# A change to a kernel

A Trainium2 kernel in Tile. Each change is traced through the code before it is run; then its result is given, and at the end why.

## The inputs

From the reference program:

~~~python
D_MODEL = 1024
BATCH = 1
SEQ = 512
DEPTH = 2
N_A = DEPTH // 2
N_B = DEPTH - N_A
POOL_WINDOWS = (2, 4, 8, 16)
POOL_GROUPS = len(POOL_WINDOWS)
GC = D_MODEL // POOL_GROUPS
N_HEADS = 16
HEAD_DIM = D_MODEL // N_HEADS
D_FF = 4 * D_MODEL
Q_BLOCK = 128
EPS = 1e-6
kernel_name = "yoco_pool_stickbreak_trunk"
_drawn_inputs = setup_inputs
def setup_inputs(seed: int = 0) -> dict:
    key = jax.random.key(seed)
    ks = jax.random.split(key, 16)
    D, HD = D_MODEL, N_HEADS * HEAD_DIM
    nrm = lambda k, shape, fan_in: jax.random.normal(k, shape, jnp.float32) * (fan_in ** -0.5)
    gain = lambda k, shape: 1.0 + 0.05 * jax.random.normal(k, shape, jnp.float32)
    return {
        "x": jax.random.normal(ks[0], (BATCH, SEQ, D), jnp.float32),
        "pool_w": nrm(ks[1], (N_A, POOL_GROUPS, GC, GC), GC),
        "pool_scale": 0.5 + jax.random.uniform(ks[2], (N_A, D), jnp.float32),
        "w_q": nrm(ks[3], (N_B, D, HD), D),
        "w_kv": nrm(ks[4], (D, 2 * HD), D),
        "kv_norm_g": gain(ks[5], (D,)),
        "w_o": nrm(ks[6], (N_B, HD, D), HD),
        "w_up": nrm(ks[7], (DEPTH, D, D_FF), D),
        "w_down": nrm(ks[8], (DEPTH, D_FF, D), D_FF),
        "mix_pre_g": gain(ks[9], (DEPTH, D)),
        "mix_post_g": gain(ks[10], (DEPTH, D)),
        "mlp_pre_g": gain(ks[11], (DEPTH, D)),
        "mlp_post_g": gain(ks[12], (DEPTH, D)),
    }
def setup_inputs(seed=0):
    import zlib
    import numpy as np
    out = dict(_drawn_inputs(seed))
    spreads = {}
    factors = {}
    for name, (base, spread) in spreads.items():
        noise = np.random.default_rng([zlib.crc32(name.encode()), seed]).standard_normal(out[name].shape)
        drawn = base * np.exp(spread * noise) if base else spread * noise
        out[name] = __import__('jax').numpy.asarray(drawn.astype(out[name].dtype))
    for name, factor in factors.items():
        out[name] = (out[name] * factor).astype(out[name].dtype)
    return out
~~~

## The kernel

This version passes the check below. Parts that the changes do not touch are left out, as marked.

~~~python
from contextlib import ExitStack, nullcontext
from functools import partial
import numpy as np
import concourse.bass as bass
import concourse.tile as tile
from concourse import mybir
from concourse._compat import with_exitstack
F32 = mybir.dt.float32
F32R = mybir.dt.float32r
ACT = mybir.ActivationFunctionType
ALU = mybir.AluOpType
P = 128
D = 1024
S = 512
T = S // P
KC = D // P
FF = 4096
NJ = FF // P
GRP = 4
GROUPS = (2, 3, 3, 3, 3)
MOST = max(GROUPS)
HEADS = 16
HD = 64
PAIRS = HEADS // 2
WINDOWS = (2, 4, 8, 16)
EPS = 1e-6
TS = [slice(t * P, (t + 1) * P) for t in range(T)]
NS = [slice(0, 512), slice(512, 1024)]
SEG = {3: (0, 512), 2: (512, 384), 1: (896, 256), 0: (1152, 128)}
NSEG = 1280
MIX_ORDER = [
    (w[0], [int(c) for c in w[1:]])
    for w in """z9 q0 S0 C0 r0 b0 z1 P00 P01 S1 L01 c00 L02 L00 q1 L03 r1 b1 M00 C1 L13 P10 P11 c01 q2 L10 q4 L12 r2 L11 c11
    b2 r4 M01 b4 s00 s01 e0 P20 q3 E0 g01 P40 c10 P21 g00 r3 A0 c40 b3 h0 l0 M11 M10 w0 v0 s11 s10 P30 N00
    P31 c20 c30 g11 c21 e1 M30 T00 E1 g10 A1 h1 M21 w1 l1 N01 s30 v1 T01 N11 H00 T11 N10 c31 T10 X00 s21 H01
    H10 M31 g30 X01 H11 g21 X11 s31 M20 X10 U0 h2 s20 U1 e3 g31 E3 A3 e2 w3 h3 g20 v3 E2 l2 N30 T30 A2 w2 U2
    l3 v2 N31 N20 T31 T20 N21 H30 H31 X30 H20 T21 X31 U3 H21 X20 X21""".split()
]
ATT_ORDER = [
    (w[0], int(w[1:2] or 0), [int(c) for c in w[2:]])
    for w in """V00 W K0 V01 N2 V02 N3 V03 J0 Q0 W V10 V11 S0 W J1 Q1 T00 T01 V13 S1 V12 A0 J2 W T10 W Q2 W W T11 A1
    S2 O00 O03 O01 J3 T21 Q3 O02 T20 S3 J4 A2 Q4 W V20 T30 S4 V21 W W J5 T31 Q5 A3 T40 W V23 T41
    V22 S5 A4 W J6 Q6 T51 T50 V30 S6 A5 J7 Q7 T60 T61 V31 S7 W W V33 V32 A6 O10 O11 T70 T71
    O12 A7 O13 E2""".split()
]
EDGE, REST, BORDER = 30, 114, 46
R_SCALE, R_MIX_POST0, R_MLP_PRE0, R_MLP_POST0, R_MIX_POST1, R_MLP_PRE1, R_MLP_POST1 = range(7)
C_MIX_PRE0, C_KV, C_MIX_PRE1 = range(3)
@with_exitstack
def trunk(ctx, tc, x, consts, gcol, grow, pw, wup, wdn, wq, wk, wv, wo, out):
    nc = tc.nc
    pool = lambda name, bufs=1, **kw: ctx.enter_context(tc.tile_pool(name=name, bufs=bufs, **kw))
    keep = pool("keep")
    work = pool("work")
    wts = pool("wts")
    psum = pool("psum", 8, space=bass.MemoryType.PSUM)
    dram = pool("dram", space=bass.MemoryType.DRAM)
    uid = [0]
    def name(s):
        uid[0] += 1
        return f"{s}{uid[0]}"
    def ps():
        return psum.tile([P, 512], F32, tag="ps", name=name("ps"))
    xt = [keep.tile([P, D + 2], F32, tag=f"x{t}", name=f"x{t}") for t in range(T)]
    ident = keep.tile([P, P], F32, tag="ident", name="ident")
    gc = keep.tile([P, 3 * KC + 32], F32, tag="gc", name="gc")[:, : 3 * KC]
# ... lines 67 to 69 left out
    mhalf = keep.tile([P, 1], F32, tag="mhalf", name="mhalf")
    nc.vector.memset(mhalf, -0.5)
    xn3 = work.tile([P, 3, D], F32, tag="xn3", name="xn3")
    turn = [0]
    def xn_tile():
        turn[0] += 1
        return xn3[:, turn[0] % 3]
    def spare_tile():
        return work.tile([P, D], F32, tag="spare", name=name("spare"))
    def gain_row(r, t=None):
        t = work.tile([P, D], F32, tag="grow", name=name("grow")) if t is None else t
        nc.sync.dma_start(t, grow[r : r + 1, :].broadcast_to((P, D)))
        return t
    behind, latest = {}, {}
    def weight(src, tiles, scaled=None):
        raw = wts.tile([P, D], F32, tag="raw", bufs=2, name=name("raw"))
        nc.sync.dma_start(raw, src)
        def later(engine):
            return tc.issue_after(behind[engine].ins) if engine in behind else nullcontext()
# ... lines 89 to 91 left out
        hi, lo = tiles
# ... lines 93 to 96 left out
        return hi, lo
    def gains(lo, n):
        def scaled(raw):
            for k in range(n):
                c = raw[:, k * D // n : (k + 1) * D // n]
                nc.scalar.mul(c, c, gc[:, lo + k : lo + k + 1])
        return scaled
    gate, queue, made, ahead, dn_pool, att_pool = [False], [], {}, 4, [None], [None]
    def want(key, src, scaled=None):
        queue.append((key, src, scaled))
    def place(k):
        if k[0] == "dn":
            return dn_pool[0].pop(0)
        if k == ("o", 6):
            both = att_pool[0].tile([P, 2, D], F32R, tag="v", bufs=2, name=name("w"))
        elif k == ("o", 7):
            return [att_pool[0].tile([P, NSEG], F32R, tag="w", bufs=2, name=name(x))[:, :D] for x in "hl"]
        else:
            count[0] += 1
            fourth = k[0] in "vkqo" and count[0] % 4 == 0 or k[0] == "up" and k[2] == GRP - 1
            both = wts.tile([P, 2, D], F32R, tag="wx" if fourth else "w", bufs=1 if fourth else 3, name=name("w"))
        return [both[:, 0], both[:, 1]]
    apart, here, kept, going = [], [], {}, []
    def keep_parts(k, hi, lo):
        kept[k] = dram.tile([2, P, D], F32, tag=f"kept{len(kept)}", name=name("kept"))
        for n, t in enumerate((hi.bitcast(F32), lo)):
            latest["sp"] = nc.sync.dma_start(kept[k][n], t)
    def split_here():
        if going and going[0][3] is not None:
            k, _, raw, hi = going.pop(0)
            keep_parts(k, hi, raw)
        if going:
            x = going[-1]
            raw, hi = x[2], xn3[:, len(here) % 3].bitcast(F32R)
            x[3] = hi
            nc.scalar.copy(hi, raw)
            nc.vector.tensor_tensor(out=raw, in0=raw, in1=hi.bitcast(F32), op=ALU.subtract)
        if here:
            k, src, _ = here.pop(0)
            n = len(here) % 4
            if n < 2:
                raw = wts.tile([P, D], F32, tag="raw", bufs=2, name=name("raw"))
            else:
                raw = spare_tile() if n == 2 else work.tile([P, D], F32, tag="grow", name=name("apart"))
            nc.sync.dma_start(raw, src)
            going.append([k, 0, raw, None])
    def split_apart(mp):
        if going and going[0][1] == 3:
            k, _, raw, hi, _ = going.pop(0)
            keep_parts(k, hi, raw)
        if apart:
            k, src, scaled = apart.pop(0)
            n = len(apart) % 5
            if n < 3:
                raw = mp.tile([P, D], F32, tag="apart", bufs=3, name=name("apart"))
            else:
                raw = spare_tile() if n == 3 else work.tile([P, D], F32, tag="grow", name=name("apart"))
            with tc.issue_after(latest["sp"].ins) if "sp" in latest else nullcontext():
                nc.sync.dma_start(raw, src)
            going.append([k, 0, raw, None, scaled])
        for x in going:
            k, n, raw, hi, scaled = x
            if n == 1:
                if scaled is not None:
                    scaled(raw)
            elif n == 2:
                hi = x[3] = apart_hi[0][:, len(kept) % 2]
                nc.scalar.copy(hi, raw)
                nc.vector.tensor_tensor(out=raw, in0=raw, in1=hi.bitcast(F32), op=ALU.subtract)
            x[1] += 1
    count, apart_hi = [0], [None]
    def make():
        k, src, scaled = queue.pop(0)
        if k in kept:
            made[k] = place(k)
            for n, t in enumerate(made[k]):
                latest["sp"] = nc.sync.dma_start(t.bitcast(F32), kept[k][n])
            return
        made[k] = weight(src, place(k), scaled)
    def fill(n=1):
        if gate[0]:
            behind.update(latest)
        for _ in range(n):
            if queue and len(made) < ahead and (queue[0][0][0] != "dn" or dn_pool[0]):
                make()
    def get(key):
        while key not in made:
            make()
        return made.pop(key)
    for l in range(2):
        if l == 1:
            n = len(queue)
            for what, i, part in ATT_ORDER:
                if what == "V" and 0 in part:
                    for h in range(2):
                        want(("v", i, h), wv[i, h], gains(C_KV * KC + 4 * h, 4))
                elif what == "J":
                    want(("k", i), wk[i], gains(C_KV * KC, KC))
                elif what == "Q":
                    want(("q", i), wq[i], gains(C_MIX_PRE1 * KC, KC))
                elif what == "O" and 0 in part or what == "E":
                    for c in range(2 * i, 2 * i + (2 if what == "O" else 4)):
                        want(("o", c), wo[c])
            apart.extend(x for x in queue[n:] if x[0][0] != "o")
            here.extend(x for x in queue[n:] if x[0][0] == "o")
            here.extend((("up", 1, j), wup[1, j], None) for j in range(4))
            queue[n - GRP : n + GRP] = queue[n : n + GRP] + queue[n - GRP : n]
        for j in range(NJ):
            want(("up", l, j), wup[l, j])
        for j in range(NJ - GRP, NJ):
            want(("dn", l, j), wdn[l, j])
    def split(src, hi, lo):
        latest["act"] = nc.scalar.copy(hi, src)
        latest["dve"] = nc.vector.tensor_tensor(out=lo, in0=src, in1=hi.bitcast(F32), op=ALU.subtract)
    def square_sum(src, junk, st, col):
        latest["act"] = nc.scalar.activation(junk, src, ACT.Square, scale=D**-0.5, accum_out=st[:, col : col + 1])
    def both_sums(st, col):
        total = st[:, col + 2 : col + 3]
        latest["dve"] = nc.vector.tensor_scalar(
            out=total, in0=st[:, col : col + 1], scalar1=st[:, col + 1 : col + 2],
            scalar2=EPS, op0=ALU.add, op1=ALU.add,
        )
        return total
    def rstd(st, col, total=None):
        total = both_sums(st, col) if total is None else total
        r = st[:, col + 3 : col + 4]
        latest["pool"] = nc.gpsimd.tensor_tensor(out=r, in0=total, in1=mhalf, op=ALU.pow)
        return r
    def in_turn(w, n):
        return w.rearrange("p (g j i) -> p g i j", j=2, i=n // 2)
    def in_order(w, n):
        return w.rearrange("p (g i j) -> p g j i", j=2, i=n // 2)
    def split_up(w, n):
        return w.rearrange("p (g j i) -> p g j i", j=2, i=n // 2)
    def by_twos(w, cut):
        half = w[:, NS[cut.start // 512]].rearrange("p (j i) -> p i j", j=2)
        lo = cut.start % 512 // 2
        return half[:, lo : lo + (cut.stop - cut.start) // 2]
    def mm3(dst, ah, al, bh, bl, start, stop):
        nc.tensor.matmul(dst, ah, bh, start=start, stop=False)
        nc.tensor.matmul(dst, ah, bl, start=False, stop=False)
        nc.tensor.matmul(dst, al, bh, start=False, stop=stop)
    xnh = keep.tile([P, KC, S], F32R, tag="xnh", name="xnh")
    xnl = keep.tile([P, KC, S], F32R, tag="xnl", name="xnl")
    early = []
    class Update:
        def __init__(self, t, gpost, scaled, gpre=None, final=False, beside=None):
            self.t, self.gpost, self.scaled, self.beside = t, gpost, scaled, beside
            self.gpre, self.final = gpre, final
            self.xn = xn_tile()
            self.st = keep.tile([P, 8], F32, tag=f"stat{t}", bufs=4, name=name("stat"))
            self.cuts, self.sums, self.total = NS, NS, None
            if final and t == T - 1:
                self.cuts = self.sums = [NS[0], slice(512, 768), slice(768, 1024)]
        def square(self, n, y, on):
            cut, st = self.cuts[n], self.st
            if n < 2:
                square_sum(y, self.xn[:, cut], st, n)
            else:
                so_far, self.total = both_sums(st, 0), st[:, 4:5]
                latest["dve"] = nc.vector.tensor_tensor_reduce(
                    out=self.xn[:, cut], in0=y, in1=y, scale=1.0 / D, scalar=so_far,
                    op0=ALU.mult, op1=ALU.add, accum_out=self.total,
                )
            with tc.issue_after(latest["dve"].ins) if n == 2 else nullcontext():
                on.tensor_tensor(out=self.product(n)[:, cut], in0=y, in1=self.gpost[:, cut], op=ALU.mult)
        def product(self, n):
            return self.beside if n and self.cuts is not NS else self.scaled
        def add(self, between=None):
            r = rstd(self.st, 0, self.total)
            if between is not None:
# ... lines 268 to 278 left out
        def rstd(self):
            self.r = rstd(self.st, 4)
        def norm(self):
            for n in NS:
                src, dst = xt[self.t][:, n], self.xn[:, n]
                if self.gpre is None:
                    latest["act"] = nc.scalar.mul(dst, src, self.r)
                else:
                    latest["dve"] = nc.vector.scalar_tensor_tensor(
                        out=dst, in0=src, scalar=self.r, in1=self.gpre[:, n], op0=ALU.mult, op1=ALU.mult
                    )
        def transpose(self, halves=range(2)):
            for h in halves:
                pt = ps()
                for c in range(4):
                    k = 4 * h + c
                    nc.tensor.transpose(pt[:, TS[c]], self.xn[:, k * P : (k + 1) * P], ident)
                v = pt.rearrange("p (k c) -> p k c", k=4)
                ks = slice(4 * h, 4 * h + 4)
                split(v, xnh[:, ks, TS[self.t]], xnl[:, ks, TS[self.t]])
    pending = {}
    def need(*tiles):
        for t in tiles:
            if t in pending:
                pending.pop(t).transpose()
    def contract(lhs, w, y, first, update=None, tiles=range(T), soon=False):
        last = len(lhs) - 1
        ups = {}
# ... lines 307 to 310 left out
            def product(n, cs):
                for c in cs:
                    (lh, ll), (wh, wl) = lhs[c], w[c]
                    mm3(
                        pds[n], lh[:, TS[t]], ll[:, TS[t]], by_twos(wh, cuts[n]), by_twos(wl, cuts[n]),
                        c == 0, c == last,
                    )
            def evacuate(n):
                part = y[t][:, cuts[n]]
                if first:
                    nc.scalar.copy(part, pds[n])
                else:
                    nc.vector.tensor_tensor(out=part, in0=pds[n], in1=part, op=ALU.add)
                if up is not None:
                    up.square(n, part, nc.vector if n else nc.gpsimd)
# ... lines 326 to 365 left out
    def y_tiles():
        return [work.tile([P, D], F32, tag=f"y{t}", name=name(f"y{t}")) for t in range(T)]
    class Seven:
        PRODUCTS = (
# ... lines 370 to 372 left out
        def __init__(self, l, first, n, mp):
            self.l, self.first, self.n, self.mp = l, first, n, mp
            self.banks, self.written, self.operands = {}, None, {}
        def load(self, second):
            n = self.n
            if second:
                w = self.w2 = xn3
            else:
                w = self.w1 = self.mp.tile([P, MOST, D], F32, tag="w1", name=name("w1"))
            src = wdn[self.l, self.first : self.first + 2 * n].rearrange("(n k) p d -> k p n d", k=2)
            nc.sync.dma_start(w[:, :n], src[1 if second else 0])
        def squares(self):
            self.r = self.mp.tile([P, 2, MOST, S], F32, tag="r", bufs=2, name=name("r"))
        def part(self, b):
            return self.r[:, b % 2, b // 2]
        def left(self, i):
# ... lines 389 to 391 left out
            if i == 0:
                self.s1 = self.mp.tile([P, MOST, S // 2], F32, tag="s1", name=name("s1"))
# ... lines 394 to 403 left out
            a = self.mp.tile([P, 2, MOST, S // 2], F32R, tag="a", bufs=2, name=name("a"))
            split(src, a[:, 0, :n], a[:, 1, :n])
            return a
        def right(self, i):
            n, key = self.n, self.PRODUCTS[i][2]
            w11, w12, w21, w22 = (w[:, :n, h] for w in (self.w1, self.w2) for h in NS)
            if i == 0:
                self.e = self.mp.tile([P, MOST, 512], F32, tag="e", name=name("e"))
# ... lines 412 to 422 left out
            w = self.mp.tile([P, 2, MOST, 512], F32R, tag="w", bufs=2, name=name("w"))
            split(src, w[:, 0, :n], w[:, 1, :n])
            return w
        def make(self, i):
            w = self.right(i)
            self.operands[i] = self.left(i), w
# ... lines 429 to 447 left out
    def mlp(l, mp, update):
# ... lines 449 to 453 left out
        steps = [n for n in range(1, 28)] if l == 0 else []
        squares = []
        written = {None}
        def up(j, pu=None):
# ... lines 458 to 463 left out
            else:
                r = mp.tile([P, S], F32, tag="rp", name=name("rp"))
            nc.scalar.activation(split_up(r, 256), in_order(pu, 256), ACT.Relu)
            nc.scalar.activation(r, r, ACT.Square)
            if j >= plain:
                if j < plain + 3:
                    if j == plain:
                        squares.append(mp.tile([P, 3, 2, S], F32R, tag="r", bufs=2, name=name("sq")))
                    a = squares[0][:, j - plain]
                else:
                    a = work.tile([P, 2, S], F32R, tag="spare", name=name("sq"))
# ... lines 475 to 479 left out
        if l == 0:
            apart_hi[0] = wts.tile([P, 2, D], F32R, tag="wx", name=name("wx"))
# ... lines 482 to 500 left out
        for g, group in enumerate(groups):
# ... lines 502 to 507 left out
            for i in range(7):
# ... lines 509 to 512 left out
                if i + 2 < 7:
# ... lines 514 to 518 left out
                    if i + 2 == 6 and coming:
                        coming.load(1)
                else:
                    if ups:
# ... lines 523 to 525 left out
                    elif i == 5:
                        piece = lambda tag, k, bufs=1: mp.tile([P, k, D], F32R, tag=tag, bufs=bufs, name=name("dn"))
                        w, e, x = piece("w1", 3), piece("e", 1), piece("w", 3, 2)
                        c, d = (piece("apart", 1, 3)[:, 0] for _ in range(2))
                        dn_pool[0] = [[w[:, 0], w[:, 1]], [w[:, 2], e[:, 0]], [c, d], [x[:, 0], x[:, 1]]]
        assert not apart and not going
        gpost = gain_row((R_MLP_POST0, R_MLP_POST1)[l])
        count[0] = 0
        w = [get(("dn", l, j)) for j in range(plain, NJ)]
        dn_pool[0] = None
        fill(ahead)
        with tc.manual_schedule(engines={mybir.EngineType.PE}):
            contract(squares[1:], w, y, False, lambda t, y: update(t, y, gpost))
    def up_block(pu, w, cols, ks=range(KC)):
        wh = w[0].rearrange("p (k c) -> p k c", k=KC)
        wl = w[1].rearrange("p (k c) -> p k c", k=KC)
        for k in ks:
            xh, xl = in_turn(xnh[:, k, cols], 256), in_turn(xnl[:, k, cols], 256)
            nc.tensor.matmul(pu[:, cols], wh[:, k, :], xh, start=k == 0, stop=False)
            nc.tensor.matmul(pu[:, cols], wh[:, k, :], xl, start=False, stop=False)
            nc.tensor.matmul(pu[:, cols], wl[:, k, :], xh, start=False, stop=k == KC - 1)
    with tc.tile_pool(name="mix0", bufs=1, reuse_waits="tile") as mp:
        warm = mp.tile([P, 512], mybir.dt.bfloat16, tag="warm", name="warm")
        nc.gpsimd.memset(warm, 0.0)
        rows_of_scale = [mp.tile([P, 512], F32, tag=f"row{n}", name=f"row{n}") for n in range(2)]
# ... lines 551 to 553 left out
        ones = mp.tile([P, P], F32, tag="ones", name="ones")
        nc.gpsimd.memset(ones, 1.0)
        edge = mp.tile([3 * EDGE, D + 2], F32, tag="edge", name="edge")
# ... lines 557 to 559 left out
        BANDS = (P, REST, BORDER)
        starts = [0, 0, 4 * P]
        bands = mp.tile([P, 4 * (P + BORDER)], F32, tag="bands", name="bands")
        nc.sync.dma_start(bands[:, : 4 * P], consts[:, : 4 * P])
        wpool = [mp.tile([P, D], F32, tag=f"pw{i}", name=f"pw{i}") for i in range(2)]
# ... lines 565 to 576 left out
        scale = mp.tile([P, D], F32, tag="scale", name="scale")
        junk = mp.tile([P, D + 2], F32, tag="junk", name="junk")
        yt = mp.tile([P, KC, S], F32, tag="yt", name="yt")
        sts, band, pys, pms, ms, xns, pts, pus = {}, {}, {}, {}, {}, {}, {}, {}
        pwarm = ps()
        def busy(n):
            for _ in range(n):
                nc.tensor.matmul(pwarm, warm[:, :P], warm, start=True, stop=True)
        def spread(n):
            pys["S", n] = ps()
            nc.tensor.matmul(pys["S", n], ones, rows_of_scale[n], start=True, stop=True)
        def spread_out(n):
            nc.scalar.copy(scale[:, NS[n]], pys.pop(("S", n)))
        def linear(i, b):
            k, g = C_MIX_PRE0 * KC + 4 * i + b, 2 * i + b // 2
            w = wpool[i][:, b * 256 : (b + 1) * 256]
            nc.vector.scalar_tensor_tensor(
                out=w, in0=w, scalar=gc[:, k : k + 1], in1=scale[:, g * 256 : (g + 1) * 256],
                op0=ALU.mult, op1=ALU.mult,
            )
        def rows(t):
            return slice(0, 3 * EDGE) if t == T else slice(0, P)
        def mean_square(t, col):
            r = rows(t)
            nc.scalar.activation(
                junk[r, : D + 1], windows[t][:, : D + 1], ACT.Square, scale=D**-0.5,
                accum_out=sts[t][r, col : col + 1],
            )
        def squares(t):
            sts[t] = keep.tile([P, 16 if t == T else 8], F32, tag=f"stat{t}", bufs=4, name=name("stat"))
# ... lines 607 to 618 left out
        def power(t, col):
            r = rows(t)
            nc.gpsimd.tensor_tensor(
                out=sts[t][r, col + 1 : col + 2], in0=sts[t][r, col : col + 1], in1=mhalf[r], op=ALU.pow
            )
        def scaled_band(t):
            kind, r = 0 if t == 0 else 2 if t == T else 1, rows(t)
            n = 4 * BANDS[kind]
            band[t] = mp.tile([P, 4 * P], F32, tag="band", bufs=3, name=f"band{t}")
            src, dst = bands[r, starts[kind] : starts[kind] + n], band[t][r, :n]
            if kind == 1:
                src = bands[:, : 4 * P].rearrange("p (w c) -> p w c", w=4)[:, :, P - REST :]
                dst = dst.rearrange("p (w c) -> p w c", w=4)
            for cut in [slice(0, 2 * P), slice(2 * P, n)] if t == 0 else [slice(0, None)]:
                nc.vector.tensor_scalar(
                    out=dst[:, cut], in0=src[:, cut], scalar1=sts[t][r, 1:2], scalar2=None, op0=ALU.mult
                )
        def pooled(t, h):
            py = pys[t, h] = ps()
            n, r = BANDS[0 if t == 0 else 2 if t == T else 1], rows(t)
            at = BORDER if t == T else P
            for i, c in enumerate(range(KC) if t == T else range(4 * h, 4 * h + 4)):
                nc.tensor.matmul(
                    py[:, i * at : i * at + n], windows[t][r, c * P : (c + 1) * P],
                    band[t][r, c // 2 * n : c // 2 * n + n], start=True, stop=True, skip_group_check=True,
                )
        def pooled_out(t, h):
            py = pys.pop((t, h))
            if t == T:
                for i in range(3):
                    src = py[:, : KC * BORDER].rearrange("p (k c) -> p k c", k=KC)[:, :, i * (EDGE // 2) :]
                    lo = (i + 1) * P
                    nc.scalar.copy(yt[:, :, lo : lo + EDGE // 2], src[:, :, : EDGE // 2])
                return
            lo = 0 if t == 0 else EDGE // 2
            off = 0 if t == 0 else lo - (P - REST)
            src = py.rearrange("p (k c) -> p k c", k=4)[:, :, off : P - lo + off]
            nc.scalar.copy(yt[:, 4 * h : 4 * h + 4, t * P + lo : (t + 1) * P], src)
        def mixed(t, h):
            pm = pms[t, h] = ps()
            for g in (2 * h, 2 * h + 1):
                o = pm[:, (g % 2) * 256 : (g % 2) * 256 + 256]
                for k in range(2):
                    ws = slice(((g % 2) * 2 + k) * 256, ((g % 2) * 2 + k) * 256 + 256)
                    nc.tensor.matmul(o, yt[:, 2 * g + k, TS[t]], wpool[h][:, ws], start=k == 0, stop=k == 1)
        def mixed_square(t, h):
            square_sum(pms[t, h], junk[:, :512], sts[t], 2 + h)
        def mixed_gain(t, h):
            if t not in ms:
                ms[t] = work.tile([P, D], F32, tag=f"y{t}", name=name("m"))
            nc.vector.tensor_tensor(out=ms[t][:, NS[h]], in0=pms[t, h], in1=gpost[:, NS[h]], op=ALU.mult)
        def total(t):
            st = sts[t]
            nc.vector.tensor_scalar(
                out=st[:, 4:5], in0=st[:, 2:3], scalar1=st[:, 3:4], scalar2=EPS, op0=ALU.add, op1=ALU.add
            )
        def added(t):
            x = xt[t][:, :D]
            nc.vector.scalar_tensor_tensor(
                out=x, in0=ms[t], scalar=sts[t][:, 5:6], in1=x, op0=ALU.mult, op1=ALU.add
            )
        def normed(t, h):
            if t not in xns:
                xns[t] = xn_tile()
            nc.vector.scalar_tensor_tensor(
                out=xns[t][:, NS[h]], in0=xt[t][:, NS[h]], scalar=sts[t][:, 7:8], in1=gpre0[:, NS[h]],
                op0=ALU.mult, op1=ALU.mult,
            )
        def transposed(t, h):
            pt = pts[t, h] = ps()
            for c in range(4):
                k = 4 * h + c
                nc.tensor.transpose(pt[:, TS[c]], xns[t][:, k * P : (k + 1) * P], ident)
        def part(t, h):
            ks = slice(4 * h, 4 * h + 4)
            return pts[t, h].rearrange("p (k c) -> p k c", k=4), xnh[:, ks, TS[t]], xnl[:, ks, TS[t]]
        def high(t, h):
            pt, hi, _ = part(t, h)
            latest["act"] = nc.scalar.copy(hi, pt)
        def low(t, h):
            pt, hi, lo = part(t, h)
            latest["dve"] = nc.vector.tensor_tensor(out=lo, in0=pt, in1=hi.bitcast(F32), op=ALU.subtract)
        def weight_high(j):
            key, src, _ = queue.pop(0)
            raw = wts.tile([P, D], F32, tag="raw", bufs=2, name=name("raw"))
            nc.sync.dma_start(raw, src)
            made[key] = place(key)
            ups_raw[j] = raw
            nc.scalar.copy(made[key][0], raw)
        def weight_low(j):
            hi, lo = made["up", 0, j]
            nc.vector.tensor_tensor(out=lo, in0=ups_raw[j], in1=hi.bitcast(F32), op=ALU.subtract)
        def half_up(j):
            pus[j] = ps(), get(("up", 0, j))
            up_block(*pus[j], slice(0, S // 2))
        steps = {
            "q": squares, "r": lambda t: power(t, 0), "b": scaled_band, "P": pooled, "c": pooled_out,
            "S": spread, "C": spread_out, "L": linear, "M": mixed, "s": mixed_square, "g": mixed_gain,
            "e": total, "E": lambda t: power(t, 4), "A": added, "w": lambda t: mean_square(t, 6),
            "v": lambda t: power(t, 6), "N": normed, "T": transposed, "H": high, "X": low,
            "h": weight_high, "l": weight_low, "U": half_up, "z": busy,
        }
        on = mybir.EngineType
        with tc.manual_schedule(engines={on.PE, on.Activation, on.DVE, on.Pool}):
            for step, which in MIX_ORDER:
                steps[step](*which)
        early.extend(pus[j] for j in range(4))
    with tc.tile_pool(name="mlp0", bufs=1, reuse_waits="tile") as mp:
        mlp(0, mp, lambda t, y, gpost: Update(t, gpost, y))
    with tc.tile_pool(name="att", bufs=1, reuse_waits="tile") as ap:
        att_pool[0] = ap
        def values(u, part):
            if u not in vs:
                w = [get(("v", u, h)) for h in range(2)]
                vs[u] = w, ap.tile([P, T, 4, HD], F32, tag="v", bufs=2, name=name("v"))
            w, v = vs[u]
            for s in part:
                need(s)
                pv = ps()
                for k in range(KC):
                    c = slice((k % 4) * 256, (k % 4) * 256 + 256)
                    mm3(
                        pv[:, :256], xnh[:, k, TS[s]], xnl[:, k, TS[s]],
                        in_turn(w[k // 4][0][:, c], 256), in_turn(w[k // 4][1][:, c], 256), k == 0, k == KC - 1,
                    )
                nc.scalar.copy(v[:, s].rearrange("p h d -> p (h d)"), pv[:, :256])
        started = {}
        def start(key):
            need(0, 1)
            started[key] = ps(), get(key)
            up_block(*started[key], slice(0, S // 2))
        def project(key):
            need(*range(T))
            if key in started:
                pq, w = started.pop(key)
                up_block(pq, w, slice(S // 2, S))
            else:
                pq = ps()
                up_block(pq, get(key), slice(0, S))
            return pq
        def qk_tile(tag):
            return ap.tile([P, S], F32R, tag=tag, name=name(tag))
        half = [slice(0, HD), slice(HD, P)]
# ... lines 762 to 791 left out
        begin = ap.tile([P, NSEG], mybir.dt.bfloat16, tag="begin", name="begin")
        nc.gpsimd.memset(begin, 0.0)
        us = [ap.tile([P, NSEG + 1 + 55 * a], F32, tag=f"u{a}", name=f"u{a}")[:, : NSEG + 1] for a in range(2)]
        for lo, n in SEG.values():
# ... lines 796 to 801 left out
        for at in [lo for lo, n in SEG.values()] + [NSEG]:
            for u in us:
                nc.gpsimd.memset(u[:, at : at + 1], 0.0)
        PARTS = (((3,), 0), ((2,), 512), ((1, 0), 896))
        def scores(qk):
            pzs = [[ps() for _ in PARTS] for a in range(2)]
            def product(a, g, i, rows, keys, first):
                o, n = SEG[i][0] - PARTS[g][1], SEG[i][1]
                nc.tensor.matmul(
                    pzs[a][g][:, o : o + n], qk[0][a][rows, TS[i]], keys[rows, :n],
                    start=first and i == PARTS[g][0][0], stop=not first and i == PARTS[g][0][-1],
                    skip_group_check=True,
                )
# ... lines 815 to 824 left out
        def weights(pzs, a):
            u = us[a]
            w = ap.tile([P, NSEG], F32, tag="w", bufs=2, name=name("w"))
# ... lines 828 to 836 left out
            e = ap.tile([P, NSEG], F32, tag="e", name=name("e"))
# ... lines 838 to 840 left out
            )
            nc.vector.tensor_tensor(out=w, in0=w, in1=e, op=ALU.mult)
            return w
        def transposed(w):
            parts = {}
            for tiles in ((0,), (1, 3), (2,)):
                pt = ps()
                c = 0
                turned = ap.tile([P, S], F32, tag="at", bufs=8, name=name("at"))
                for s in tiles:
                    parts[s] = turned, c
                    for i in range(s, T):
                        at = SEG[i][0] + s * P
                        nc.tensor.transpose(pt[:, c : c + P], w[:, at : at + P], ident)
                        c += P
                latest["act"] = nc.scalar.copy(turned[:, :c], pt[:, :c])
            return parts
        def mix_pair(p):
            po, v = ps(), vs[p // 2][1]
            with tc.manual_schedule(engines={mybir.EngineType.PE}):
                for s in range(T):
                    for a in range(2):
                        turned, c = parts[p, a][s]
                        nc.tensor.matmul(
                            po[half[a], s * P :], v[:, s, (2 * p + a) % 4], turned[:, c : c + S - s * P],
                            start=s == 0, stop=s == T - 1, skip_group_check=True,
                        )
            if p < PAIRS - 1:
                both = ap.tile([P, D], F32R, tag="ohl", bufs=5, name=name("ohl"))
            else:
                both = ap.tile([P, NSEG], F32R, tag="e", name=name("ohl"))[:, :D]
            split(po, both[:, NS[0]], both[:, NS[1]])
            os[p] = both[:, NS[0]], both[:, NS[1]]
        vs, os, wos, y = {}, {}, {}, y_tiles()
        def out_proj(u, n, tiles, update=None):
            if u not in wos:
                wos[u] = [get(("o", 2 * u + c)) for c in range(n)]
                if update is not None:
                    behind.update(latest)
                    fill(2)
            region = tc.manual_schedule(engines={mybir.EngineType.PE}) if update else nullcontext()
            with region:
                contract([os[2 * u + c] for c in range(n)], wos[u], y, u == 0, update, tiles, update is not None)
        qs, ks, ws, parts = {}, {}, {}, {}
        for what, i, part in ATT_ORDER:
            if what == "V":
                values(i, part)
            elif what == "W":
                split_here()
            elif what == "N":
                need(i)
            elif what == "K":
                start(("k", i))
            elif what == "J":
                ks[i] = keys(i)
            elif what == "Q":
# ... lines 897 to 915 left out
    with tc.tile_pool(name="mlp1", bufs=1, reuse_waits="tile") as mp:
        ended = []
        def ending(t, y, gpost):
            ended.append(y)
            return Update(t, gpost, y, final=True, beside=ended[0])
        mlp(1, mp, ending)
def constants():
    s, t = np.arange(P)[:, None], np.arange(P)[None, :]
    eye = (s == t).astype(np.float32)
    first, border = [], []
    for w in WINDOWS:
        inside = ((s <= t) & (s > t - w)).astype(np.float32)
        first.append(inside / np.minimum(t + 1, w).astype(np.float32) - eye)
        later = inside / np.float32(w) - eye
        cut = EDGE // 2
        at = np.zeros((P, BORDER), np.float32)
        for i in range(3):
            at[i : 3 * EDGE : 3, i * cut : (i + 1) * cut] = later[:EDGE, cut:EDGE]
        border.append(at)
    return np.concatenate([*first, *border, eye], axis=1).astype(np.float32)
def kernel(x, pool_w, pool_scale, w_q, w_kv, kv_norm_g, w_o, w_up, w_down,
           mix_pre_g, mix_post_g, mlp_pre_g, mlp_post_g):
    import concourse.bacc as bacc
    from concourse.bass_utils import run_bass_kernel_spmd
    a = {k: np.asarray(v) for k, v in locals().items() if not k.startswith(("bacc", "run"))}
    col = lambda g: g.reshape(KC, P).T
    blocks = lambda w, n: w.reshape(KC, P, -1, n).transpose(2, 1, 0, 3)
    twos = lambda w: w.reshape(*w.shape[:-1], 2, D // 4, 2).swapaxes(-1, -2).reshape(w.shape)
    wv = blocks(a["w_kv"][:, D:], 256).reshape(4, P, KC, P, 2).swapaxes(-1, -2)
    wv = wv.reshape(4, P, 2, D).transpose(0, 2, 1, 3)
    arrays = {
        "x": a["x"][0],
        "consts": constants(),
        "gcol": np.concatenate([col(a["mix_pre_g"][0]), col(a["kv_norm_g"]), col(a["mix_pre_g"][1])], 1),
        "grow": np.stack([
            a["pool_scale"][0], a["mix_post_g"][0], a["mlp_pre_g"][0], a["mlp_post_g"][0],
            a["mix_post_g"][1], a["mlp_pre_g"][1], a["mlp_post_g"][1],
# ... lines 953 to 963 left out
    for key, v in arrays.items():
        v = np.ascontiguousarray(v)
        given[f"in_{key}"] = v
        args.append(nc.dram_tensor(f"in_{key}", v.shape, mybir.dt.from_np(v.dtype), kind="ExternalInput").ap())
    args.append(nc.dram_tensor("out_0", (S, D), F32, kind="ExternalOutput").ap())
# ... lines 969 to 973 left out
~~~

## The check

Each version is built for the chip and then run in the instruction-level simulator with its race detector on. The run must end, and the outputs must be finite and agree with the reference within bounds. A version can fail by a data race, a semaphore race, a deadlock, NaN or inf, wrong values, a read of memory that it has not written, or a refusal by the build. The simulator fills memory that was never written with NaN and refuses most reads of bytes that still belong to an earlier tile. Tile gives a tile its slot at its first write; tiles of one tag take their slots in the order in which the code first writes them, while other ready work may be reordered; a deadlock over slots is found when the kernel is built. The race detector takes semaphore waits and drains, with what follows from them, as order. Queue order serves between TensorE's matmuls and transposes, except in the row-tile case below; on another engine it does not order a compute instruction's write after an earlier compute instruction's read, whatever the distance. It also counts as data races, when nothing orders them, two engines on one PSUM bank and 32-partition quadrant, reads included; two matmuls from different row tiles of one tiling mode into one bank and quadrant; and two Pool instructions in which different Q7 cores both read or both write the same 16 partitions, the cores being counted from each operand's start partition. A wait on an engine's compute instruction covers its earlier compute instructions. Most reads of SBUF or PSUM bytes last written under another tensor's name are refused, padding included.

## Change 1, to the kernel above

~~~diff
--- before.py
+++ after.py
@@ -38,11 +38,14 @@
 ]
 ATT_ORDER = [
     (w[0], int(w[1:2] or 0), [int(c) for c in w[2:]])
-    for w in """V00 W K0 V01 N2 V02 N3 V03 J0 Q0 W V10 V11 S0 W J1 Q1 T00 T01 V13 S1 V12 A0 J2 W T10 W Q2 W W T11 A1
-    S2 O00 O03 O01 J3 T21 Q3 O02 T20 S3 J4 A2 Q4 W V20 T30 S4 V21 W W J5 T31 Q5 A3 T40 W V23 T41
-    V22 S5 A4 W J6 Q6 T51 T50 V30 S6 A5 J7 Q7 T60 T61 V31 S7 W W V33 V32 A6 O10 O11 T70 T71
-    O12 A7 O13 E2""".split()
+    for w in """V5 K0 N2 N3 F3 V3 J0 Q0 F2 S0 V1 J1 Q1 F1 V0 T00 T01 V2 F4 V4 S1 V6 A0 W J2 W Q2 T10 T11 S2 A1 W W J3 Q3
+    T20 T21 O00 S3 A2 W W J4 O01 Q4 T30 T31 S4 A3 W W J5 O02 Q5 T40 T41 S5 A4 W W J6 O03 Q6 T50 T51 S6 A5 W W J7 Q7
+    T60 T61 S7 W W A6 O10 O11 O12 T70 T71 O13 A7 E2""".split()
 ]
+VALUES = (
+    (0, "11", (0, 0)), (1, "s3", None), (2, "s2", None), (3, "22", None), (4, "s1", None),
+    (5, "12", (1, 0)), (6, "s4", (1, 1)),
+)
 EDGE, REST, BORDER = 30, 114, 46
 R_SCALE, R_MIX_POST0, R_MLP_PRE0, R_MLP_POST0, R_MIX_POST1, R_MLP_PRE1, R_MLP_POST1 = range(7)
 C_MIX_PRE0, C_KV, C_MIX_PRE1 = range(3)
@@ -140,26 +143,75 @@
                 raw = spare_tile() if n == 2 else work.tile([P, D], F32, tag="grow", name=name("apart"))
             nc.sync.dma_start(raw, src)
             going.append([k, 0, raw, None])
+    def value_forms():
+        steps = [[] for _ in range(27)]
+        for h in range(2):
+            names = "B0 D3 A1 E2 C4 G3".split() if h == 0 else "B0 D1 A2 E3 C4 G1".split()
+            spot = {x[0]: int(x[1]) for x in names}
+            source = {"A": (0, 0), "B": (0, 1), "C": (1, 0), "D": (1, 1)}
+            got = {}
+            def load(x, h=h, got=got, spot=spot):
+                t = got[x] = buffer(spot[x])
+                with tc.issue_after(latest["sp"].ins) if "sp" in latest else nullcontext():
+                    nc.sync.dma_start(t, wv[source[x]][h])
+            def scale(x, h=h, got=got):
+                gains(C_KV * KC + 4 * source[x][0] + 2 * h, 2)(got[x])
+            def make_form(out, x, y, op, got=got, spot=spot):
+                if out not in got:
+                    got[out] = buffer(spot[out])
+                nc.vector.tensor_tensor(out=got[out], in0=got[x], in1=got[y], op=op)
+            def parts_of(x, got=got):
+                hi = apart_hi[0][:, len(kept) % 2]
+                raw = got[x]
+                nc.scalar.copy(hi, raw)
+                nc.vector.tensor_tensor(out=raw, in0=raw, in1=hi.bitcast(F32), op=ALU.subtract)
+                got[x] = raw, hi
+            def store(x, i, h=h, got=got):
+                raw, hi = got[x]
+                keep_parts(("v", i, h), hi, raw)
+            minus, plus = ALU.subtract, ALU.add
+            listed = [
+                [(load, "B"), (load, "D")],
+                [(scale, "B"), (scale, "D"), (load, "A")],
+                [(make_form, "E", "D", "B", minus), (scale, "A")],
+                [(make_form, "B", "B", "A", minus)],
+                [(parts_of, "B"), (load, "C")],
+                [(store, "B", 4), (make_form, "G", "E", "A", plus), (scale, "C")],
+                [(parts_of, "E")],
+                [(store, "E", 1), (make_form, "C", "C", "G", minus)],
+                [(parts_of, "G")],
+                [(store, "G", 2), (parts_of, "C")],
+                [(store, "C", 3)],
+            ]
+            for n, jobs in enumerate(listed):
+                steps[8 * h + n].extend(jobs)
+        return steps
+    def buffer(n):
+        if n < 3:
+            return apart_raw[0][:, n]
+        return spare_tile() if n == 3 else work.tile([P, D], F32, tag="grow", name=name("apart"))
+    form_steps, apart_raw = [], [None]
     def split_apart(mp):
+        if not form_steps:
+            form_steps.extend(value_forms())
+            apart_raw[0] = mp.tile([P, 3, D], F32, tag="apart", name=name("apart"))
+        n = split_apart.n = getattr(split_apart, "n", -1) + 1
+        for job, *rest in form_steps[n]:
+            job(*rest)
         if going and going[0][1] == 3:
             k, _, raw, hi, _ = going.pop(0)
             keep_parts(k, hi, raw)
-        if apart:
+        if apart and n >= 16:
             k, src, scaled = apart.pop(0)
-            n = len(apart) % 5
-            if n < 3:
-                raw = mp.tile([P, D], F32, tag="apart", bufs=3, name=name("apart"))
-            else:
-                raw = spare_tile() if n == 3 else work.tile([P, D], F32, tag="grow", name=name("apart"))
-            with tc.issue_after(latest["sp"].ins) if "sp" in latest else nullcontext():
+            raw = buffer((0, 2, 1, 3, 4)[(n - 16) % 5])
+            with tc.issue_after(latest["sp"].ins):
                 nc.sync.dma_start(raw, src)
             going.append([k, 0, raw, None, scaled])
         for x in going:
-            k, n, raw, hi, scaled = x
-            if n == 1:
-                if scaled is not None:
-                    scaled(raw)
-            elif n == 2:
+            k, m, raw, hi, scaled = x
+            if m == 1:
+                scaled(raw)
+            elif m == 2:
                 hi = x[3] = apart_hi[0][:, len(kept) % 2]
                 nc.scalar.copy(hi, raw)
                 nc.vector.tensor_tensor(out=raw, in0=raw, in1=hi.bitcast(F32), op=ALU.subtract)
@@ -187,9 +239,13 @@
         if l == 1:
             n = len(queue)
             for what, i, part in ATT_ORDER:
-                if what == "V" and 0 in part:
+                if what == "V":
                     for h in range(2):
-                        want(("v", i, h), wv[i, h], gains(C_KV * KC + 4 * h, 4))
+                        at = VALUES[i][2]
+                        if at is None:
+                            want(("v", i, h), None)
+                        else:
+                            want(("v", i, h), wv[at][h], gains(C_KV * KC + 4 * at[0] + 2 * h, 2))
                 elif what == "J":
                     want(("k", i), wk[i], gains(C_KV * KC, KC))
                 elif what == "Q":
@@ -197,7 +253,7 @@
                 elif what == "O" and 0 in part or what == "E":
                     for c in range(2 * i, 2 * i + (2 if what == "O" else 4)):
                         want(("o", c), wo[c])
-            apart.extend(x for x in queue[n:] if x[0][0] != "o")
+            apart.extend(x for x in queue[n:] if x[0][0] in "kq" and x[0][1] < 4)
             here.extend(x for x in queue[n:] if x[0][0] == "o")
             here.extend((("up", 1, j), wup[1, j], None) for j in range(4))
             queue[n - GRP : n + GRP] = queue[n : n + GRP] + queue[n - GRP : n]
@@ -526,7 +582,8 @@
                     elif i == 5:
                         piece = lambda tag, k, bufs=1: mp.tile([P, k, D], F32R, tag=tag, bufs=bufs, name=name("dn"))
                         w, e, x = piece("w1", 3), piece("e", 1), piece("w", 3, 2)
-                        c, d = (piece("apart", 1, 3)[:, 0] for _ in range(2))
+                        both = piece("apart", 3)
+                        c, d = both[:, 0], both[:, 1]
                         dn_pool[0] = [[w[:, 0], w[:, 1]], [w[:, 2], e[:, 0]], [c, d], [x[:, 0], x[:, 1]]]
         assert not apart and not going
         gpost = gain_row((R_MLP_POST0, R_MLP_POST1)[l])
@@ -727,21 +784,78 @@
         mlp(0, mp, lambda t, y, gpost: Update(t, gpost, y))
     with tc.tile_pool(name="att", bufs=1, reuse_waits="tile") as ap:
         att_pool[0] = ap
-        def values(u, part):
-            if u not in vs:
-                w = [get(("v", u, h)) for h in range(2)]
-                vs[u] = w, ap.tile([P, T, 4, HD], F32, tag="v", bufs=2, name=name("v"))
-            w, v = vs[u]
-            for s in part:
-                need(s)
-                pv = ps()
-                for k in range(KC):
-                    c = slice((k % 4) * 256, (k % 4) * 256 + 256)
-                    mm3(
-                        pv[:, :256], xnh[:, k, TS[s]], xnl[:, k, TS[s]],
-                        in_turn(w[k // 4][0][:, c], 256), in_turn(w[k // 4][1][:, c], 256), k == 0, k == KC - 1,
-                    )
-                nc.scalar.copy(v[:, s].rearrange("p h d -> p (h d)"), pv[:, :256])
+        v_all = ap.tile([P, T, HEADS, HD], F32, tag="v", name="v")
+        v_rows = v_all.rearrange("p t h d -> p t (h d)")
+        left, sums, chain = {}, {}, []
+        xh4 = lambda x, k, n: x[:, 4 * k : 4 * k + 4, n * 256 : n * 256 + 256]
+        def quarter():
+            return ap.tile([P, 4, 256], F32, tag="ohl", bufs=6, name=name("s"))
+        def form(i):
+            on = nc.vector.tensor_tensor
+            high = {x: xh4(xnh, int(x[1]) - 1, int(x[0]) - 1).bitcast(F32) for x in ("11", "12", "21", "22")}
+            low = {x: xh4(xnl, int(x[1]) - 1, int(x[0]) - 1).bitcast(F32) for x in ("11", "12", "21", "22")}
+            if i == 3:
+                s, z = sums[3], other = quarter(), quarter()
+                on(out=s, in0=high["11"], in1=high["21"], op=ALU.subtract)
+                on(out=z, in0=low["11"], in1=low["21"], op=ALU.subtract)
+                on(out=s, in0=s, in1=z, op=ALU.add)
+            elif i == 2:
+                s, z = sums[1], sums[2] = quarter(), quarter()
+                on(out=s, in0=high["21"], in1=high["22"], op=ALU.add)
+                on(out=z, in0=low["21"], in1=low["22"], op=ALU.add)
+                on(out=s, in0=s, in1=z, op=ALU.add)
+                on(out=z, in0=s, in1=high["11"], op=ALU.subtract)
+                on(out=z, in0=z, in1=low["11"], op=ALU.subtract)
+                s = z
+            elif i == 1:
+                s = sums[1]
+            else:
+                s = sums[2]
+                on(out=s, in0=high["12"], in1=s, op=ALU.subtract)
+                on(out=s, in0=s, in1=low["12"], op=ALU.add)
+            hi, lo = (quarter().bitcast(F32R) for _ in range(2))
+            split(s, hi, lo)
+            left[f"s{i}"] = hi, lo
+        def value_product(i):
+            key = VALUES[i][1]
+            w = [get(("v", i, h)) for h in range(2)]
+            tokens = {0: 0, 5: 0}.get(i, 1)
+            linked = i in (0, 2, 4, 6)
+            for t in range(2):
+                if key in left:
+                    a = [[x[:, q, TS[t]] for q in range(4)] for x in left[key]]
+                else:
+                    n, k = int(key[0]) - 1, int(key[1]) - 1
+                    need(2 * n + t)
+                    a = [[x[:, 4 * k + q, TS[2 * n + t]] for q in range(4)] for x in (xnh, xnl)]
+                if not linked:
+                    bank = ps()
+                elif i == 0:
+                    bank = ps()
+                    chain.append(bank)
+                else:
+                    bank = chain[t]
+                for q in range(4):
+                    cols = NS[q % 2]
+                    for n, (x, z) in enumerate(((0, 0), (0, 1), (1, 0))):
+                        nc.tensor.matmul(
+                            bank, a[x][q], in_turn(w[q // 2][z][:, cols], 512),
+                            start=(i == 0 or not linked) and q == 0 and n == 0, stop=q == 3 and n == 2,
+                            skip_group_check=True,
+                        )
+                def to(tokens, half, add):
+                    part = v_rows[:, 2 * tokens + t, NS[half]]
+                    if add:
+                        nc.vector.tensor_tensor(out=part, in0=bank, in1=part, op=ALU.add)
+                    else:
+                        nc.scalar.copy(part, bank)
+                if i == 1:
+                    to(1, 1, False)
+                    to(1, 0, True)
+                else:
+                    to(*{0: (0, 0, True), 2: (1, 0, True), 3: (1, 0, False), 4: (1, 1, True),
+                         5: (0, 0, False), 6: (0, 1, False)}[i])
+            fill()
         started = {}
         def start(key):
             need(0, 1)
@@ -846,7 +960,7 @@
             for tiles in ((0,), (1, 3), (2,)):
                 pt = ps()
                 c = 0
-                turned = ap.tile([P, S], F32, tag="at", bufs=8, name=name("at"))
+                turned = ap.tile([P, S], F32, tag="at", bufs=6, name=name("at"))
                 for s in tiles:
                     parts[s] = turned, c
                     for i in range(s, T):
@@ -856,22 +970,22 @@
                 latest["act"] = nc.scalar.copy(turned[:, :c], pt[:, :c])
             return parts
         def mix_pair(p):
-            po, v = ps(), vs[p // 2][1]
+            po = ps()
             with tc.manual_schedule(engines={mybir.EngineType.PE}):
                 for s in range(T):
                     for a in range(2):
                         turned, c = parts[p, a][s]
                         nc.tensor.matmul(
-                            po[half[a], s * P :], v[:, s, (2 * p + a) % 4], turned[:, c : c + S - s * P],
+                            po[half[a], s * P :], v_all[:, s, 2 * p + a], turned[:, c : c + S - s * P],
                             start=s == 0, stop=s == T - 1, skip_group_check=True,
                         )
             if p < PAIRS - 1:
-                both = ap.tile([P, D], F32R, tag="ohl", bufs=5, name=name("ohl"))
+                both = ap.tile([P, D], F32R, tag="ohl", bufs=6, name=name("ohl"))
             else:
                 both = ap.tile([P, NSEG], F32R, tag="e", name=name("ohl"))[:, :D]
             split(po, both[:, NS[0]], both[:, NS[1]])
             os[p] = both[:, NS[0]], both[:, NS[1]]
-        vs, os, wos, y = {}, {}, {}, y_tiles()
+        os, wos, y = {}, {}, y_tiles()
         def out_proj(u, n, tiles, update=None):
             if u not in wos:
                 wos[u] = [get(("o", 2 * u + c)) for c in range(n)]
@@ -884,7 +998,9 @@
         qs, ks, ws, parts = {}, {}, {}, {}
         for what, i, part in ATT_ORDER:
             if what == "V":
-                values(i, part)
+                value_product(i)
+            elif what == "F":
+                form(i)
             elif what == "W":
                 split_here()
             elif what == "N":
@@ -941,8 +1057,7 @@
     col = lambda g: g.reshape(KC, P).T
     blocks = lambda w, n: w.reshape(KC, P, -1, n).transpose(2, 1, 0, 3)
     twos = lambda w: w.reshape(*w.shape[:-1], 2, D // 4, 2).swapaxes(-1, -2).reshape(w.shape)
-    wv = blocks(a["w_kv"][:, D:], 256).reshape(4, P, KC, P, 2).swapaxes(-1, -2)
-    wv = wv.reshape(4, P, 2, D).transpose(0, 2, 1, 3)
+    wv = a["w_kv"][:, D:].reshape(2, 2, 2, P, 2, 256, 2).transpose(0, 4, 1, 3, 2, 6, 5).reshape(2, 2, 2, P, D)
     arrays = {
         "x": a["x"][0],
         "consts": constants(),
~~~

### Trace

1. Hunks in order.
- `ATT_ORDER`, `VALUES`: seven value products V0 to V6, forms F1 to F4, a new order of J, Q, S, T, A, O, W.
- `value_forms`, `buffer`, `split_apart`: combinations of weight blocks in the three slices of one `apart` tile, `spare` and `grow`; results go to `kept`.
- Wants: V wants two tiles each; `apart` keeps only k and q with index below 4.
- `piece("apart", 3)`: one tile in place of two.
- `value_product`, `form`, `v_all`: tag `v` becomes one [P, 4, 16, 64] tile; quarters use `ohl`; two chain banks of tag `ps`.
- `at` 8 to 6 bufs, `ohl` 5 to 6, `mix_pair` reads `v_all`.
- Host layout of `wv`.

2. Is the algebra right? E = D-B, B becomes B-A, G = E+A, C becomes C-G. Left sides: s1 = x21+x22, s2 = s1-x11, s3 = x11-x21, s4 = x12-s2. V5 copies x12·C into (0,0) and V0 adds x11·A. V3 copies x22·(C-G) to (1,0). V1 copies s3·E to (1,1) and adds it to (1,0). The chain holds P1, then adds s2·G (added to (1,0)), then s1·(B-A) (added to (1,1)), then s4·D (copied to (0,1)). This is the Winograd form, with all four blocks complete.

3. Does the layout match? The host array is (k block, column block, h, p, q, parity, 256). `in_turn(..., 512)` restores column order with j=2, i=256. `w[q // 2][z][:, NS[q % 2]]` meets chunk `4 * k + q`. Gains start at `4 * source[x][0] + 2 * h`, two columns of 512. They agree.

4. Are weight buffers reused too early? h=0: B slot 0 is stored at step 5 and reloaded at 8. A's slot 1 is last read at 5 and reloaded at 8. E's slot 2 is stored at 7 and reloaded at 9. G leaves `spare` at 9 and E takes it at 10. h=1 stores at 13, 15, 17, 18. The k/q items load at n=16..23: slot 0 (free since 13), slot 2, slot 1 (G stored at 17), spare, grow (C stored at 18). The last store is at n=26, the 27th call, so `assert not apart and not going` can hold. Halves of `apart_hi` alternate with `len(kept)`. Tile's access history orders the overlaps.

5. Are quarters sufficient? F3 takes four; s and z die, hi3/lo3 live to V1. F2 adds sums1, sums2, hi2, lo2: six live. F1 follows V1, so hi1/lo1 fit. F4 follows V2. Six `ohl` slots carry it. Later os 0..4 live at A4 and six at A5 at most. `at` holds six at T00 T01, all consumed at A0.

6. Does the chain overrun PSUM? Two chain banks are held from V0 to V6. T00 and T01 use three each, S1 uses six in `pzs`: 2+6 = 8, and V6 opens no bank. V2's matmul without start follows V0's; the PSUM page says the written bits remain, so accumulation continues, and a synchronized read in mid-group is allowed by the Trainium skill's PSUM page.

7. Tag `v`: `v_all` is asked for without bufs (pool default 1), while `place` still asks `("o", 6)` of tag `v` with `bufs=2`. How the builder resolves two counts for one tag is not settled by the code or by the Trainium skill; it stays open as a risk of refusal.

8. W count: previously 14, now 1+1+2+2+2+2+2+2 = 14. Twelve loads plus two finishing trips fit. `raw` (2 bufs) is now also needed by `weight` for k4..k7, q4..q7, which are no longer kept. Items loaded at W3/W4 hold both until W5/W6; k4 is consumed after that, and the W work needs no k4.

9. Do weight slots survive the new order? `place` counts v, k, q, o together: three `w` slots, and every fourth in `wx` with `bufs=1`. Queue order: v5 (1,2), v3 (3,4), k0 5, q0 6, v1 (7,8), k1 9, q1 10, v0 (11,12), v2 (13,14), v4 (15,16), v6 (17,18), k2 19, q2 20, k3 21, q3 22, o0 23, o1 24, k4 25, q4 26, k5 27, q5 28, k6 29. So o1 is in `wx`, and q5 is the next tile of `wx`. The reset `count[0] = 0` does not move this: if the first four v tiles came before it, the shift is four, the same residue.

10. When is o1 released? `wos[u] = [get(("o", 2 * u + c)) ...]` happens at O00, and O00, O01, O02, O03 all read it. The order is `J5 O02 Q5 T40 T41 S5 A4 W W J6 O03`. Hence q5's slot waits for O03's matmuls, while Q5, which reads q5, stands before O03 in the code.

11. Can O03 be moved ahead of Q5? Its data (os 0 and 1, o0, o1, y) do not depend on Q5, and without `update` there is no manual region, so reordering must be tested against slots. `project` opens `pq = ps()` for Q5, first written by a matmul with q5. TensorE writes only PSUM, and `psum` with its `ps()` tag is the one PSUM pool visible; `contract`'s opening lines are left out, but its `pds` are the matmul outputs. Tiles of one tag are first written in code order, so O03's bank cannot be first written before Q5's bank. Q5's bank waits for q5, q5 waits for `wx`, `wx` waits for O03, O03 waits behind Q5's bank. A cycle.

12. Does the old order have it? There o0, o1 are 11 and 12 and the next `wx` tile is q4 (16). The sequence `O00 O03 O01 J3 T21 Q3 O02 ... Q4` finishes all four O0 parts before Q4, and between them only k3 (13) and q3 (14) are needed. The old code therefore closes; spreading O00..O03 over J4, Q4, J5, Q5, J6 opens the cycle.

13. Weighing: algebra, layouts, buffer turns and PSUM counts close. The `wx` cycle is on every schedule, given first writes in code order, and is found at build. The `bufs` mismatch on tag `v` is an earlier possible refusal, but rests on unknown builder behaviour. The forecast is a deadlock over slots: q5 waiting for o1's `wx` slot.

Verdict before the run: it deadlocks (chance of passing: 8 in 100).

### Result

The version was refused by the build.

~~~text
AssertionError: In a pool, same tags must have the same bufs, align_bytes and offset, but bufs 2 != 1 or align_bytes 32 != 32 or offset None != None for v
  line 412, in contract: fill()
  line 233, in fill: make()
  line 223, in make: made[k] = place(k)
  line 114, in place: both = att_pool[0].tile([P, 2, D], F32R, tag="v", bufs=2, name=name("w"))
~~~

## Trying a fix

Step 7 found it: `place` asks tag `v` with bufs 2 for `("o", 6)`, `v_all` with 1. One 16 KiB slot holds either, so `place` must ask one. Steps 10 and 11 find q5 waiting on O03 behind it; O01 to O03 move before J4.

~~~diff
--- before.py
+++ after.py
@@ -40,5 +40,5 @@
     (w[0], int(w[1:2] or 0), [int(c) for c in w[2:]])
     for w in """V5 K0 N2 N3 F3 V3 J0 Q0 F2 S0 V1 J1 Q1 F1 V0 T00 T01 V2 F4 V4 S1 V6 A0 W J2 W Q2 T10 T11 S2 A1 W W J3 Q3
-    T20 T21 O00 S3 A2 W W J4 O01 Q4 T30 T31 S4 A3 W W J5 O02 Q5 T40 T41 S5 A4 W W J6 O03 Q6 T50 T51 S6 A5 W W J7 Q7
+    T20 T21 O00 O01 O02 O03 S3 A2 W W J4 Q4 T30 T31 S4 A3 W W J5 Q5 T40 T41 S5 A4 W W J6 Q6 T50 T51 S6 A5 W W J7 Q7
     T60 T61 S7 W W A6 O10 O11 O12 T70 T71 O13 A7 E2""".split()
 ]
@@ -112,5 +112,5 @@
             return dn_pool[0].pop(0)
         if k == ("o", 6):
-            both = att_pool[0].tile([P, 2, D], F32R, tag="v", bufs=2, name=name("w"))
+            both = att_pool[0].tile([P, 2, D], F32R, tag="v", name=name("w"))
         elif k == ("o", 7):
             return [att_pool[0].tile([P, NSEG], F32R, tag="w", bufs=2, name=name(x))[:, :D] for x in "hl"]
~~~

Both requests for `v` now agree, and the slot stays at two old slots' 16 KiB. The tile for o6 waits for A7, which needs nothing from it; E2 comes later. With every O0 part before J4, o0 and o1 are released by earlier code, and the queue order is unchanged. Left-out fills, the two `raw` buffers shared with `split_here`, and the untested value path remain risks, so passing is roughly even. Chance of passing: 50 in 100.

The patched version passed the check.

The run confirms that the counts for `v` agree and that the whole patched version passes in the simulator; it was not run on a chip. It cures the fault. It gives up o6's load before A7 and the spread of O01 to O03. The second hunk was not run alone, so the deadlock is unproven. "`place` must ask one" is too strong: a tag of its own for o6 would serve if 8 KiB is free.

## Why change 1 failed

Within a pool, all requests for one tag must have the same `bufs`, `align_bytes` and `offset`; the rule comes from the message. A request that names no count takes the pool's, here that of `tc.tile_pool(name="att", bufs=1, reuse_waits="tile")`. In the passing kernel, `values` named the same count for its tile as `place` did, and that agreement protected the line. The conflict shows when a `fill()` inside `contract` reaches the key through `make`.

On a chip. The build refuses this version, so no program exists and nothing reaches a chip.

The trace in hindsight. Step 7 found the deciding pair but left it open, and step 13 set it below the deadlock as unknown builder behaviour. The change itself hinted at the rule: it kept the other repeated tags whose counts it touched equal, both `ohl` requests at 6 and `apart` with its `piece`. Order also decides: `place` runs while the code is being traced, before slots are scheduled, so a refusal there precedes any deadlock over slots.

The `wx` cycle of steps 9 to 12 was never run alone. The count to o1 at 24 and q5 at 28 holds, and a deadlock is likely. The patched version does not have it: its order puts `O03` before `J4`.

Step 5 overcounts "six at A5": in the order of change 1, `O03` precedes `A5` and consumes os 0 and 1, so at most five `ohl` outputs are live together.

To carry over. When a change adds a request for a pool tag, or alters its `bufs`, `align_bytes` or `offset`, be it by an explicit argument or by falling back to the default, compare every other request for that tag in the same pool, helpers such as `place` included. A mismatch met while the code is traced outranks a slot deadlock that would be found later.
